# A change to a kernel

A Trainium2 kernel in Tile. Each change is traced through the code before it is run; then its result is given, and at the end why.

## The inputs

From the reference program:

~~~python
D_MODEL = 1024
BATCH = 1
SEQ = 1024
DEPTH = 2
DEC_BATCH = 8
DEC_SEQ = 8
PAST_LEN = 1024
PAGE_SIZE = 128
N_META = 16
CONV_WIDTH = 4
CHUNK = 64
BLOCK = 128
FRONT_PAD = BLOCK - N_META
DN_HEADS = 4
DN_DK = 128
DN_DV = 128
DN_QK = DN_HEADS * DN_DK
DN_V = DN_HEADS * DN_DV
DN_CONV = 2 * DN_QK + DN_V
SSM_HEADS = 4
SSM_HEADDIM = 64
SSM_GROUPS = 2
SSM_STATE = 128
SSM_INNER = SSM_HEADS * SSM_HEADDIM
SSM_BC = SSM_GROUPS * SSM_STATE
SSM_CONV = SSM_INNER + 2 * SSM_BC
SWA_Q_HEADS = 4
SWA_KV_HEADS = 2
SWA_HEAD_DIM = 64
SWA_Q = SWA_Q_HEADS * SWA_HEAD_DIM
SWA_KV = SWA_KV_HEADS * SWA_HEAD_DIM
WINDOW = 128
ROPE_THETA = 10000.0
D_MIX = DN_V + SSM_INNER + SWA_Q
D_FF = -(-8 * D_MODEL // (3 * 256)) * 256
IN_WIDTHS = (DN_CONV, DN_V, DN_HEADS, DN_HEADS, SSM_CONV, SSM_INNER, SSM_HEADS, SWA_Q, SWA_KV, SWA_KV)
D_IN = sum(IN_WIDTHS)
kernel_name = "hymba_style_deltanet_ssd_swa_decoder_step"
~~~

The reference program's inputs, by name, type and shape:

~~~text
x_prompt: float32 [1, 1024, 1024]
x_sample: float32 [8, 8, 1024]
state_dn: float32 [2, 8, 4, 128, 128]
state_dn_conv: float32 [2, 8, 3, 1536]
state_ssm: float32 [2, 8, 4, 64, 128]
state_ssm_conv: float32 [2, 8, 3, 768]
cache_swa_k: float32 [2, 8, 128, 2, 64]
cache_swa_v: float32 [2, 8, 128, 2, 64]
meta_tokens: float32 [16, 1024]
w_in: float32 [2, 1024, 3596]
dn_conv_w: float32 [2, 4, 1536]
dn_a_log: float32 [2, 4]
dn_dt_bias: float32 [2, 4]
dn_norm_w: float32 [2, 128]
ssm_conv_w: float32 [2, 4, 768]
ssm_conv_b: float32 [2, 768]
ssm_a_log: float32 [2, 4]
ssm_dt_bias: float32 [2, 4]
ssm_d: float32 [2, 4]
ssm_norm_w: float32 [2, 256]
swa_sinks: float32 [2, 4]
w_out: float32 [2, 1024, 1024]
g_pre_mix: float32 [2, 1024]
g_post_mix: float32 [2, 1024]
g_pre_ffn: float32 [2, 1024]
g_post_ffn: float32 [2, 1024]
w_ffn_in: float32 [2, 1024, 5632]
w_ffn_out: float32 [2, 2816, 1024]
~~~

## The kernel

This version passes the check below. Parts that the changes do not touch are left out, as marked.

~~~python
from contextlib import ExitStack
import numpy as np
import concourse.bass as bass
import concourse.tile as tile
from concourse import mybir
F32 = mybir.dt.float32
F16 = mybir.dt.float16
I32 = mybir.dt.int32
AF = mybir.ActivationFunctionType
ALU = mybir.AluOpType
AX = mybir.AxisListType
PSUM = bass.MemoryType.PSUM
DRAM = bass.MemoryType.DRAM
DEPTH = 2
NT = 9
NTOK = 1104
D = 1024
NF = 22
WS = 128.0
XS = 4.0
DS = 1.0 / (WS * XS)
GROUPS = ((0, 384), (384, 384), (768, 336))
RW = 1131
HT = NTOK // 2
CH = ((0, 256), (256, 296))
HB = ((0, 512), (1696, 1184))
HS = 0.5 * DS * DS * XS
# ... lines 28 to 33 stand in the diff
    f = np.float32
    ar = np.arange
    j = ar(128)
    seg = np.concatenate([ar(64) // 8, np.full(16, 8)])
# ... lines 38 to 67 left out
    inv = (10000.0 ** (-ar(32) / 32.0)).astype(f)
# ... lines 69 to 93 left out
NG = 23
NOW = -1.0
class Plan:
# ... lines 97 to 99 left out
        self.clk = dict.fromkeys("TVSGD", 0.0)
        self.wr = {}
        self.done = {}
        self.banks, self.start, self.acc = {}, {}, {}
        self.tasks = []
        self.last = 0.0
    @staticmethod
    def box(a):
        row, pn = a.ap[0]
        lo = a.offset % row if row else a.offset
        p0 = a.offset // row if row else 0
        hi = lo + 1 + sum((n - 1) * s for s, n in list(a.ap)[1:])
# ... lines 112 to 189 left out
    def mark(self, *keys):
        for key in keys:
            self.done[key] = self.last
    def add(self, prio, gen):
        self.tasks.append([prio, 0.0, None, gen])
        self.tasks.sort(key=lambda x: x[0])
    def run(self, *until):
        done = self.done
# ... lines 198 to 238 left out
def build(tc, A, depth=DEPTH):
    nc = tc.nc
    P = Plan()
    V, S, G, T, DQ = (P.engine(e, k) for e, k in ((nc.vector, "V"), (nc.scalar, "S"), (nc.gpsimd, "G"),
                                                 (nc.tensor, "T"), (nc.sync, "D")))
    dma = DQ.dma_start
    mark, done = P.mark, P.done
    es = ExitStack()
    def pool(name, bufs=1, space=None, stack=es, **k):
        if space is not None:
            k["space"] = space
        if stack is not es:
            k["reuse_waits"] = "tile"
        return stack.enter_context(tc.tile_pool(name=name, bufs=bufs, **k))
    def act(out, in_, func=AF.Copy, **k):
        S.activation(out=out, in_=in_, func=func, **k)
    def stt(out, a, s, b, op0, op1):
        V.scalar_tensor_tensor(out, a, s, b, op0=op0, op1=op1)
    def tt(out, a, b, op):
        n = 1
        for x in out.shape[1:]:
            n *= x
        t = {k: max(P.clk[k], P.clk["T"]) + P.RATE[k][0] * n for k in "VG"}
        (V if t["V"] <= t["G"] else G).tensor_tensor(out, a, b, op=op)
# ... lines 263 to 267 left out
    MUL, ADD, SUB, MAX = ALU.mult, ALU.add, ALU.subtract, ALU.max
# ... lines 269 to 271 left out
    wp = pool("w", 3)
    xnp = pool("xn")
    sm = pool("small", 2)
    abp = pool("ab", 2)
    bigp = pool("big", NG)
    psd = pool("psd", 2, PSUM)
    psm = pool("psm", 1, PSUM)
    drp = pool("dram", 1, DRAM)
# ... lines 280 to 287 left out
    MHALF, HALF = (cpool.tile([128, NT], F32, name=n) for n in ("mhalf", "half"))
    G.memset(MHALF, -0.5)
    G.memset(HALF, 0.5)
    ident, U, U8, ONES, OB8, SEGM = (K32(n) for n in ("ident", "u", "u8", "ones", "ob8", "segm"))
# ... lines 292 to 298 stand in the diff
        t = psm.tile([128, 512], F32, tag=tag, bufs=n, name="ps_" + tag)
        P.take(tag, n, t)
        return t
    def v4(p):
        return p.rearrange("p (a c) -> p a c", a=4)
    alt = [0]
    def pd(wide=False):
        if wide:
            alt[0] += 1
            k = alt[0] // 2 % 3
            if k:
                return PS("o" if k == 1 else "inv")
        return psd.tile([128, 512], F32, tag="d", name="pd")
    live = [0]
    def room(n):
        return lambda: live[0] + n <= NG
    def hold(n=1):
        live[0] += n
        assert live[0] <= NG, live[0]
    def free(n=1):
        live[0] -= n
    def big(shape, dt, name):
        return bigp.tile(shape, dt, tag="g", name=name)
    def later(key, fn, n=0):
        def g():
            yield (key,)
            fn()
# ... lines 326 to 332 stand in the diff
    def want(key, src, n, where):
        queue.append((key, src, n, where))
    took, split = [0], [0]
    seven = [False]
    def load7(my, key, src):
        r = []
        seven[0] = True
        for z in range(2):
            yield lambda: wfree["raw"] > 0
            wfree["raw"] -= 1
            r.append(rawp.tile([128, 1024], F32, tag="raw", name="raw"))
# ... lines 344 to 347 left out
        for k in range(4):
            yield lambda: split[0] == my and ("ffn", key[1]) in done and wfree["w2"] + wfree["w"] > 0
            where = "w2" if wfree["w2"] else "w"
            wfree[where] -= 1
            w = (w2p[0] if where == "w2" else wp).tile([128, 2, 1024], F16, tag=where, name="wsp")
# ... lines 353 to 360 left out
            elif k == 1:
# ... lines 362 to 365 left out
                tt(c, c, a, SUB)
            elif k == 2:
                yield from put(0, b)
                yield from put(1, d)
                wfree["raw"] += 1
            else:
                yield from put(0, c)
                wfree["raw"] += 1
                split[0] += 1
# ... lines 375 to 380 stand in the diff
            if wfree["raw"] == 0 or took[0] == len(queue) or seven[0]:
                continue
            my = took[0]
            took[0] += 1
            key, src, n, where = queue[my]
            if where == "s":
                yield from load7(my, key, src)
                continue
# ... lines 389 to 407 stand in the diff
                hold()
# ... lines 409 to 419 stand in the diff
    def drop(key):
        w, where = slab.pop(key)
        if where == "g":
            free()
        else:
            wfree[where] += 1
    def first_load(s):
        key = ("wA", 0, s)
        hold(2)
        raw = big([128, 1024], F32, "raw")
# ... lines 430 to 434 left out
        slab[key] = (w, "g")
# ... lines 436 to 441 left out
    def rsqrt(x, C, n, mul, add, tag):
        y = sm.tile([128, n], F32, tag="rq_y" + tag, name="rqy")[:C]
        G.tensor_scalar(y, x, mul, add, op0=MUL, op1=ADD)
        yield None
        power(y, y, -0.5)
        yield None
        return y
    def squares(x, C, i, dst, ss, halves=False):
# ... lines 450 to 459 left out
    def norm_t(xt, C, i, gb, dst, xs, tag, halves=False):
        ss = sm.tile([128, 1], F32, tag="ss" + tag, name="ss")
        squares(xt, C, i, dst, ss, halves)
        yield None
        r = yield from rsqrt(ss[:C], C, 1, 1.0 / (D * XS * XS), EPS / (XS * XS), tag)
        stt(xs[:C], xt[:C], r, gb[:C], MUL, MUL)
        yield None
        for hf in range(2):
            yield "tr" if hf == 0 else "ch"
            p = v4(PS("tr" if hf == 0 else "ch"))
            for a in range(4):
                T.transpose(p[:, a, :C], xs[:C, (hf * 4 + a) * 128:(hf * 4 + a + 1) * 128], ident[:C, :C])
            hi, lo = (dst[:, hf * 4:hf * 4 + 4, z] for z in range(2))
            pc = p[:, :, :C]
            if halves and i == 8:
                hi, lo = (t.rearrange("p k (s c) -> p k s c", s=2)[:, :, :, 512:] for t in (hi, lo))
                pc = pc.rearrange("p k (s c) -> p k s c", s=2)
            else:
                o = at2(i) if halves else i * 128
                hi, lo = (t[:, :, o:o + C] for t in (hi, lo))
            act(hi, pc)
            V.tensor_tensor(lo, pc, hi, op=SUB)
            yield NOW if hf == 0 else None
    def post_norm(C, gb, xt, m, i, dst, halves=False):
        ss = sm.tile([128, 1], F32, tag="ss2", name="ss2")
        squares(m, C, i, dst, ss, halves)
        yield None
        tt(m[:C], m[:C], gb[:C], MUL)
        r = yield from rsqrt(ss[:C], C, 1, 1.0 / D, EPS, "p")
        stt(xt[:C], m[:C], r, xt[:C], MUL, ADD)
        yield None
# ... lines 491 to 494 left out
    def mm3x(out, xh, xl, wh, wl, first, last):
        T.matmul(out, lhsT=xh, rhs=wh, start=first, stop=False)
        T.matmul(out, lhsT=xh, rhs=wl, start=False, stop=False)
        T.matmul(out, lhsT=xl, rhs=wh, start=False, stop=last)
    def dense_ws(p, w, xn, g):
        g0, gn = g
        for kt in range(8):
# ... lines 502 to 505 left out
    def dense_tok(p, X, ws, i, n, kts=range(8)):
        C = tsz(i)
        for kt in kts:
# ... lines 509 to 512 left out
            xh, xl = X(kt, 0, i * 128, C), X(kt, 1, i * 128, C)
# ... lines 514 to 529 left out
    def put_mixed(mx, c0, n, ps, p0=0, pn=128, view=None):
        hi = mx[p0:p0 + pn, 0, c0:c0 + n]
        lo = mx[p0:p0 + pn, 1, c0:c0 + n]
        if view is not None:
            hi, lo = view(hi), view(lo)
        act(hi, ps, scale=XS)
        stt(lo, ps, XS, hi, MUL, SUB)
    def seqv(a):
        return a.rearrange("p (b s) -> p b s", b=8)
    class Layer:
        pass
    LY = [Layer() for _ in range(depth + 1)]
    for l, L in enumerate(LY[:depth]):
# ... lines 543 to 549 stand in the diff
        for s in range(0 if l else 4, 4):
            want(("wA", l, s), A["wtA"][l, s].rearrange("p a b -> p (a b)"), 1024, "g")
        for s in range(4):
            want(("wB", l, s), A["wtB"][l, s].rearrange("p a b -> p (a b)"), 536, ("xn", l, 6))
        for ci in list(range(16, 22)) + [h * 4 + t for h in range(4) for t in (1, 0, 2, 3)]:
            want(("wf", l, ci), A["wf"][l, ci].rearrange("p a b -> p (a b)"), 1024, "w")
        for s in range(8):
            want(("wo", l, s), A["wo"][l, s].rearrange("p a b -> p (a b)"), 1024, ("proj", l) if s > 2 else "w")
        for c in range(NF):
            src = [A["wfi"][l, 2 * c + z].rearrange("p a b -> p (a b)") for z in range(2)]
            if c < NPL:
                for z in range(2):
# ... lines 562 to 588 stand in the diff
        hold()
        tm = big([128, 2, 512], F32, "tm")
        xv = L.xn2.rearrange("p (b k) z (s c) -> s b p k z c", b=2, s=2)
        def put(d, f):
            act(d[:, :, 0], f)
            tt(d[:, :, 1], f, d[:, :, 0], SUB)
        def part(x, q):
            return x[:, :, :, q * 128:min(q * 128 + 128, HT)]
# ... lines 597 to 599 left out
        for q in it:
            f, g = temps(q)
            a11, a12, a21, a22 = (part(xv[s, b], q) for s in range(2) for b in range(2))
# ... lines 603 to 620 left out
        for q in own:
            f, g = temps(q)
            a11, a21 = part(xv[0, 0], q), part(xv[1, 0], q)
# ... lines 624 to 632 left out
    def dense():
        for L in LY[:depth]:
# ... lines 635 to 678 left out
            for h in range(4):
# ... lines 680 to 683 left out
                key = ("wf", l, h * 4 + 3)
# ... lines 685 to 704 left out
            for hf in range(2):
                yield tuple(wo[hf * 4:hf * 4 + 4])
                for i in part:
# ... lines 708 to 711 left out
                    for q in range(2):
                        a = abp.tile([128, 256], F32, tag="a", name="mo")
                        act(a[:C], p[:C, q * 256:q * 256 + 256], scale=DS)
                        key = ("mo", l, i, hf, q)
# ... lines 716 to 722 left out
            L.xn2 = xnp.tile([128, 8, 2, NTOK], F16, tag="xn", name="xn")
            mark(("gains", l))
            for i in range(NT):
# ... lines 726 to 734 left out
                xt = big([128, D], F32, "xt")
# ... lines 736 to 738 left out
                for hf in range(2):
                    p = pd()
                    ws = wo[hf * 4:hf * 4 + 4]
# ... lines 742 to 745 left out
                    else:
                        yield from dense_tok(p, mx, ws, i, 512)
                        act(ms, p[:C], scale=DS)
# ... lines 749 to 751 left out
                P.add(1, out_post(L, i, m, xt))
            for k in wo:
                drop(k)
            free(8)
            P.add(0, when([("xn2", l, i) for i in range(NT)], lambda: free(2)))
# ... lines 757 to 766 stand in the diff
                    pgu = []
                    for gu in range(2):
                        p = pd(True)[:, :gn]
                        pgu.append(p)
                        for kt in range(8):
                            o = gu * 512 + kt % 4 * 128
                            w = slab[wk[kt // 4]][0]
                            mm3(p, w[:, 0, o:o + 128], w[:, 1, o:o + 128], L.xn2[:, kt, 0, g0:g0 + gn],
                                L.xn2[:, kt, 1, g0:g0 + gn], kt == 0, kt == 7)
                            yield NOW
# ... lines 777 to 786 stand in the diff
                        drop(w)
                    mark(("hid", l, c))
                if c == NPL - 1:
                    mark(("plain", l, k))
            yield room(1)
            hold()
            U = big([128, 2, HT], F32, "U")
            xv = L.xn2.rearrange("p (b k) z (s c) -> s b p k z c", b=2, s=2)
# ... lines 795 to 804 stand in the diff
                    w = slab[("wi", l, c, sl)][0][:, o]
                    p = [PS(t) if t != "d" else psd.tile([128, 512], F32, tag="d", name="pd") for t in
                         (("d", "d"), ("inv", "inv"), ("o", "o"), ("tr", "ch"))[turn % 4]]
                    turn += 1
                    for kt in range(4):
                        wh, wl = (w[:, z * 512 + kt * 128:z * 512 + kt * 128 + 128] for z in range(2))
                        x = ops[n][:, kt]
                        for z in range(2):
                            for q, (c0, cn) in zip(p, CH):
                                T.matmul(q[:, :cn], lhsT=wh, rhs=x[:, z, c0:c0 + cn], start=kt + z == 0, stop=False)
                        for q, (c0, cn) in zip(p, CH):
                            T.matmul(q[:, :cn], lhsT=wl, rhs=x[:, 0, c0:c0 + cn], start=False, stop=kt == 3)
                        if kt < 3:
                            yield NOW
                    if o or sl == 3:
# ... lines 820 to 826 stand in the diff
                        elif n == 2:
                            V.tensor_tensor(b1, q, ua, op=ADD)
                            a = abp.tile([128, 384], F32, tag="a", name="a")[:, :cn]
                            act(a, b1, AF.Tanh, scale=DS * 0.5)
                            stt(b1, a, 1.0, b1, ADD, MUL)
# ... lines 832 to 893 stand in the diff
        for i in it:
            C = tsz(i)
            yield room(1)
            hold()
            xt = big([128, D], F32, "xt")
            dma(xt[:C], A["x"][i * 128:i * 128 + C, :])
            yield None
            yield (("gb0",),)
            yield from norm_t(xt, C, i, L.gb0, L.xn, xt, "n")
# ... lines 903 to 907 left out
        V.tensor_reduce(nm, s, axis=AX.X, op=MAX)
        V.tensor_tensor(nm, nm, sink, op=MAX)
        es_ = sm.tile([128, 4], F32, tag="es" + tag, name="es")[:C, :H]
        V.tensor_tensor(es_, sink, nm, op=SUB)
# ... lines 912 to 918 left out
        V.tensor_tensor(dn, dn, es_, op=ADD)
# ... lines 920 to 1061 left out
        o1 = swp.tile([128, 2, 128], F32, name="o1")
# ... lines 1063 to 1067 left out
        V.tensor_tensor(o2, o2, rd.unsqueeze(2).to_broadcast([128, 2, 64]), op=MUL)
# ... lines 1069 to 1078 left out
        q7, q8 = L.qkv[3][:, 1, :], L.qkv[4][:, 0, :]
# ... lines 1080 to 1101 left out
        act(e12, e12, AF.Exp, scale=-1.0)
# ... lines 1103 to 1106 left out
        V.tensor_tensor(s12, s12, e12, op=MUL)
        V.tensor_tensor(q12, s12, s12, op=MUL)
# ... lines 1109 to 1117 left out
        L.dt = s12[:, :, 8:12]
# ... lines 1119 to 1131 left out
        L.gc, L.E, L.gl, L.gls = gc, E, gl, gls
# ... lines 1133 to 1154 left out
        V.tensor_tensor(dec, gt, gc, op=SUB)
# ... lines 1156 to 1169 left out
        key = ("wf", l, ci)
# ... lines 1171 to 1225 left out
        act(lt, lt, AF.Exp, scale=-1.0)
        mk = U[:, None, :] if C == 128 else U8[:80, None, :]
        G.tensor_tensor(lt, lt, mk.to_broadcast([C, n, C]), op=MUL)
    QUADS = ((0, 1, 2, 3), (4, 5, 6, 7), (8,))
# ... lines 1230 to 1232 left out
    def dn_x(L, h, nm):
        def then(u, tmp):
            l, H = L.l, L.HS[h]
            X = H[nm] = {"u": u, "c": compact(u, L.gp.tile([128, 80], F32, tag="c" + nm, bufs=3, name="c" + nm))}
# ... lines 1237 to 1241 left out
            a = L.gp.tile([128, NT], F32, tag="ss" + nm, bufs=3, name="ss" + nm)
# ... lines 1243 to 1260 left out
            b2, d2 = (L.gp.tile([128, NT], F32, tag=n, bufs=3, name=n) for n in ("b2", "d2"))
# ... lines 1262 to 1294 left out
            G.tensor_tensor(M, M, H["b2"][:C, b[0]:b[0] + n].unsqueeze(2).to_broadcast([C, n, C]), op=MUL)
# ... lines 1296 to 1374 left out
    def dn_prep(L):
        l, gc = L.l, L.gc
        for h in range(4):
            H = L.HS[h]
            for b in PAIRS:
# ... lines 1380 to 1383 left out
                X = big([128, 4, 2, 128], F32, "prep")
# ... lines 1385 to 1516 left out
    def dn_gate(L, h, qd, b, og):
        l, dnp, H = L.l, L.dnp, L.HS[h]
        C, n = tsz(b[0]), len(b)
        yield (("og", l, h, qd), ("sz", l, h))
        if qd == 0:
            L.mixed[h] = big([128, 2, NTOK], F16, "mixed")
        sso = sm.tile([128, 4], F32, tag="sso", name="sso")
        src = og
# ... lines 1525 to 1531 stand in the diff
        vts(eq[:C, :n], H["ssq"][:C, b[0]:b[0] + n], EPS, EPS * 128 * 128, ADD, MUL)
        yield None
        V.tensor_tensor(sso[:C, :n], sso[:C, :n], eq[:C, :n], op=ADD)
        f = yield from rsqrt(sso[:C, :n], C, n, 1.0 / 128, 0.0, "o")
        for k0 in range(0, n, 2):
            m = min(2, n - k0)
            on = dnp.tile([128, 2, 128], F32, tag="on", bufs=2, name="on")
            V.tensor_tensor(on[:C, :m], src[:C, k0:k0 + m], f[:, k0:k0 + m].unsqueeze(2).to_broadcast([C, m, 128]),
# ... lines 1540 to 1547 left out
            c0 = (b[0] + k0) * 128
            g_ = dnp.tile([128, 2, 128], F32, tag="on", bufs=2, name="g_")[:, :m, :C]
            szv = H["sz"][:, c0:c0 + m * C].rearrange("p (a c) -> p a c", a=m)
            V.tensor_tensor(g_, p[:, :m, :C], szv, op=MUL)
            hi, lo = (L.mixed[h][:, z, c0:c0 + m * C].rearrange("p (a c) -> p a c", a=m) for z in range(2))
# ... lines 1553 to 1565 left out
        def r2(tag, bufs=1):
# ... lines 1567 to 1610 left out
    def ssm_seq(L):
# ... lines 1612 to 1621 left out
        for i in range(NT):
# ... lines 1623 to 1679 left out
            if i == 8:
                mark(("hT", l))
                later(("hT", l), lambda: dma(A["ssm_p"][l], h2))
                for g in range(2):
# ... lines 1684 to 1706 left out
                    later(("hs", l, g), lambda g=g: dma(A["ssm_s"][l, g], hs[g]), 1)
                    yield None
                free()
            yield None
        yield (("ssm", l, 7), ("ssm", l, 8))
        free(6)
        mark(("ssmend", l))
    def ssm_gate(L, i, y, nwy):
        l, C = L.l, tsz(i)
# ... lines 1716 to 1722 stand in the diff
        r = yield from rsqrt(ss[:C], C, 2, 1.0 / 128, EPS, "y")
        yg = y[:C].rearrange("p (g r) d -> p g (r d)", g=2)
        V.tensor_tensor(yg, yg, r.unsqueeze(2).to_broadcast([C, 2, 128]), op=MUL)
        yield None
        if i == 0:
            for g in range(2):
                L.mixed[4 + g] = big([128, 2, NTOK], F16, "mixed")
# ... lines 1730 to 1733 left out
        for g in range(2):
            hi, lo = (L.mixed[4 + g][:, z, i * 128:i * 128 + C] for z in range(2))
            act(hi, pt_[:, g * 128:g * 128 + C], scale=nwy[:, g:g + 1])
            stt(lo, pt_[:, g * 128:g * 128 + C], nwy[:, g:g + 1], hi, MUL, SUB)
        mark(("ssm", l, i))
        yield None
    def out_post(L, i, m, xt):
        l, C = L.l, tsz(i)
        yield (("out", l, i), ("gains", l))
        yield from post_norm(C, L.gpo, xt, m, i, L.xn2, True)
        dma(xd[2 * l][i * 128:i * 128 + C, :], xt[:C])
        yield from norm_t(xt, C, i, L.gpf, L.xn2, m, "x", True)
# ... lines 1746 to 1781 stand in the diff
        for n, shp in (("cw", [128, 18, 5]), ("vec", [128, 28]), ("nw", [128, 3])):
            t = lpool.tile(shp, F32, tag="lp_" + n, name="lp_" + n)
            dma(t, A[n][l])
            setattr(L, n, t)
        yield room(2)
        hold(2)
        L.csw = []
        for n in ("csa", "csb"):
            L.csw.append(big([128, A[n].shape[1]], F32, n))
# ... lines 1791 to 1797 left out
        act(L.cw, L.cw, scale=0.5)
        L.nwd = sm.tile([128, 1], F32, tag="nwd", name="nwd")
# ... lines 1800 to 1804 left out
    L = LY[0]
    L.xn = xnp.tile([128, 8, 2, NTOK], F16, tag="xn", name="xn")
    hold()
    for L in LY[:depth]:
        order_loads(L)
    L = LY[0]
    it = iter(range(NT))
    L.gb0 = big([128, D], F32, "gb0")
# ... lines 1813 to 1829 left out
    for L in LY[:depth]:
        l = L.l
        mx_st = ExitStack()
        L.gp = pool("gp", 1, stack=mx_st)
        L.coll = L.gp.tile([128, 18, 27], F32, tag="coll", bufs=1, name="coll")
        mark(("gp", l))
        sub = ExitStack()
        L.swp = pool("swa", 1, stack=sub)
# ... lines 1838 to 1842 left out
        sub = ExitStack()
        L.ssp = pool("ssm", 1, stack=sub)
        it = iter(range(NT))
# ... lines 1846 to 1850 left out
        sub = ExitStack()
        L.dnp = pool("dn", 2, stack=sub)
        it = iter([(h, b) for h in range(4) for b in QUADS])
# ... lines 1854 to 1860 left out
        dma(A["cso"][l], L.coll)
        sub.close()
        mx_st.close()
        sub = ExitStack()
        w2p[0] = pool("w2", 3, stack=sub)
        wfree["w2"] = 3
        sst = ExitStack()
        L.stp = pool("st", 1, stack=sst)
        L.st = L.stp.tile([128, 3, 4, 2, HT], F16, name="st")
# ... lines 1870 to 1888 stand in the diff
OUTS = {
    "y": (NTOK, D), "dn_p": (DEPTH, 4, 128, 128), "dn_s": (DEPTH, 4, 128, 8, 128),
    "cso": (DEPTH, 128, 18, 27), "ssm_p": (DEPTH, 128, 256), "ssm_s": (DEPTH, 2, 128, 8, 128),
    "k_p": (DEPTH, 128, 128), "v_p": (DEPTH, 128, 128), "k_s": (DEPTH, 8, 128, 128), "v_s": (DEPTH, 8, 128, 128),
}
def prep(inp):
    a = {k: np.asarray(v) for k, v in inp.items()}
    f = np.float32
    L = a["w_in"].shape[0]
    c = np.ascontiguousarray
    o = {}
    o["x"] = np.concatenate([a["meta_tokens"], a["x_prompt"][0, :1008], a["x_sample"].reshape(64, D),
                             a["x_prompt"][0, 1008:]], 0)
    w = a["w_in"].reshape(L, 8, 128, -1)
    o["wf"] = c(np.stack([w[..., s:s + 128].transpose(0, 2, 1, 3) for s in IN_TILES], 1))
    wq = w[..., 3084:3340].reshape(L, 8, 128, 2, 2, 64).swapaxes(3, 4).reshape(L, 8, 128, 256)
    o["wtA"] = c(np.concatenate([wq, w[..., 3340:3596]], -1).reshape(L, 4, 2, 128, 512).transpose(0, 1, 3, 2, 4))
    wb = np.concatenate([w[..., 2824:3080], w[..., 2048:2056], w[..., 3080:3084]], -1)
    o["wtB"] = c(wb.reshape(L, 4, 2, 128, 268).transpose(0, 1, 3, 2, 4))
    wo = a["w_out"].reshape(L, 4, 2, 128, 2, 512)
# ... lines 1909 to 1915 stand in the diff
    cwt = np.concatenate([cwt, cb], 1)
    o["cw"] = c(cwt.reshape(L, 5, 18, 128).transpose(0, 3, 2, 1))
    vec = np.concatenate([np.zeros((L, 4), f), a["dn_dt_bias"], a["ssm_dt_bias"], a["dn_a_log"], a["ssm_a_log"],
                          a["ssm_d"], a["swa_sinks"]], 1)
    o["vec"] = c(np.broadcast_to(vec[:, None], (L, 128, 28)))
    o["snk"] = c(np.broadcast_to(a["swa_sinks"][:, None, :, None], (L, 4, 4, 8)).reshape(L, 128, 1))
    o["nw"] = c(np.stack([a["dn_norm_w"], a["ssm_norm_w"][:, :128], a["ssm_norm_w"][:, 128:]], 2))
    st = np.concatenate([a["state_dn_conv"], a["state_ssm_conv"]], 3)
    o["cst"] = c(st.reshape(L, 8, 3, 18, 128).transpose(0, 3, 4, 1, 2))
# ... lines 1925 to 1931 left out
def post(r, L=DEPTH):
# ... lines 1933 to 1941 left out
    return tuple(c(t) for t in (
        yp, ys, r["dn_p"][:, None], cp[..., :1536], sp, cp[..., 1536:],
        r["k_p"].reshape(L, 1, 128, 2, 64), r["v_p"].reshape(L, 1, 128, 2, 64),
        r["dn_s"].transpose(0, 3, 1, 2, 4), cS[..., :1536], sS, cS[..., 1536:],
        r["k_s"].reshape(L, 8, 128, 2, 64), r["v_s"].reshape(L, 8, 128, 2, 64)))
def make(arrays, depth=DEPTH):
    import concourse.bacc as bacc
    nc = bacc.Bacc("TRN2", target_bir_lowering=False, num_devices=1)
    A = {n: nc.dram_tensor(n, a.shape, mybir.dt.from_np(a.dtype), kind="ExternalInput").ap()
         for n, a in arrays.items()}
    for n, s in OUTS.items():
        A[n] = nc.dram_tensor(n, s, F32, kind="ExternalOutput").ap()
# ... lines 1954 to 1962 left out
~~~

## The check

Each version is built for the chip and then run in the instruction-level simulator with its race detector on. The run must end, and the outputs must be finite and agree with the reference within bounds. A version can fail by a data race, a semaphore race, a deadlock, NaN or inf, wrong values, a read of memory that it has not written, or a refusal by the build. The simulator fills memory that was never written with NaN and refuses most reads of bytes that still belong to an earlier tile. Tile gives a tile its slot at its first write; tiles of one tag take their slots in the order in which the code first writes them, while other ready work may be reordered; a deadlock over slots is found when the kernel is built.

## Change 1, to the kernel above

~~~diff
--- before.py
+++ after.py
@@ -28,6 +28,9 @@
 NPL = 3
 NPT = 3
 EPS = 1e-6
+FSEQ = (1, 2, 5, 6, 3, 7, 4)
+FW = {1: (0, 0), 2: (1, 0), 5: (0, 1), 6: (1, 1), 3: (1, 1), 7: (0, 0), 4: (1, 0)}
+FT = ((0, 2, 1, 3), (4, 6, 5, 7))
 def tsz(i):
     return 128 if i < 8 else 80
 def const_arrays():
@@ -292,7 +295,6 @@
     id16 = K16("ident")
     zd = drp.tile([depth, NTOK, 256], F32, name="zd")
     od = drp.tile([depth, NT, 128, D], F32, name="od")
-    md = drp.tile([depth, NT, 128, 768], F32, name="md")
     xd = [drp.tile([NTOK, D], F32, name=f"xd{i}") for i in range(2 * depth)]
     def PS(tag):
         n = {"tr": 1, "inv": 2, "ch": 1, "o": 2}[tag]
@@ -326,7 +328,7 @@
             free(n)
             mark((key, "st"))
         P.add(0, g())
-    wfree = {"w": 3, "w2": 0, "f": 0, "raw": 2}
+    wfree = {"w": 3, "w2": 0, "raw": 2}
     w2p = [None]
     slab = {}
     queue = []
@@ -375,6 +377,16 @@
             slab[key + (k,)] = (w, where)
             mark(key + (k,))
             yield NOW
+    def tchain(l, s):
+        return LY[l].tcx[:, s * 2048:s * 2048 + (2048 if s < 5 else 1024)].bitcast(F32)
+    def winograd_t(key, raw):
+        t = tchain(*key[1::2])
+        n = key[2]
+        if n < 7 and n > 4:
+            V.tensor_tensor(t, raw, t, op=SUB)
+            return t
+        V.tensor_tensor(raw, *((t, raw) if n == 7 else (raw, t)), op=SUB)
+        return raw
     def loader():
         while True:
             yield lambda: wfree["raw"] > 0 and took[0] < len(queue) and not seven[0]
@@ -389,19 +401,28 @@
             wfree["raw"] -= 1
             raw = rawp.tile([128, 1024], F32, tag="raw", name="raw")[:, :n]
             dma(raw, src)
+            if where == "t" and key[2] == 5:
+                yield (("tc", key[1]),)
+                dma(tchain(*key[1::2]), A["wfo"][key[1], 0, 0, :, 2 * key[3]:2 * key[3] + n // 512, :]
+                    .rearrange("p a b -> p (a b)"))
             yield None
             def avail():
                 if split[0] != my:
                     return False
+                if where == "t":
+                    return ("ffn", key[1]) in done and (
+                        wfree["w2"] > 0 if key[2] != 4 or key[3] == 5 else live[0] < NG)
                 if where == "f":
-                    return ("ffn", key[1]) in done and wfree["w2"] + wfree["w"] + wfree["f"] > 0
+                    return ("ffn", key[1]) in done and wfree["w2"] + wfree["w"] > 0
                 if where == "w":
                     return wfree["w"] > 0
                 return live[0] < NG and (where == "g" or where in done)
             yield avail
             yield P.clk["V"]
             if where == "f":
-                where = "w2" if wfree["w2"] else "w" if wfree["w"] else "f"
+                where = "w2" if wfree["w2"] else "w"
+            elif where == "t":
+                where = "g" if key[2] == 4 and key[3] < 5 else "w2"
             elif where != "w":
                 where = "g"
             if where == "g":
@@ -409,11 +430,16 @@
             else:
                 wfree[where] -= 1
             split[0] += 1
-            pl, tag = {"g": (bigp, "g"), "f": (bigp, "g"), "w": (wp, "w"), "w2": (w2p[0], "w2")}[where]
+            pl, tag = {"g": (bigp, "g"), "w": (wp, "w"), "w2": (w2p[0], "w2")}[where]
+            x = raw
+            if key[0] == "w2" and key[2] not in (1, 2, 3):
+                x = winograd_t(key, raw)
             w = pl.tile([128, 2, n], F16, tag=tag, name="wsp")
-            act(w[:, 0, :n], raw, scale=WS)
-            stt(w[:, 1, :n], raw, WS, w[:, 0, :n], MUL, SUB)
+            act(w[:, 0, :n], x, scale=WS)
+            stt(w[:, 1, :n], x, WS, w[:, 0, :n], MUL, SUB)
             wfree["raw"] += 1
+            if key[0] == "w2" and key[2:] == (4, 5):
+                mark(("tcend", key[1]))
             slab[key] = (w, where)
             mark(key)
             yield NOW
@@ -543,7 +569,7 @@
         L.l, L.first, L.last = l, l == 0, l == depth - 1
         L.mixed, L.qkv, L.sw, L.kT, L.qT, L.sx, L.SS = {}, [], {}, {}, {}, {}, {}
         L.HS = [{"D": {}, "X": {}} for _ in range(4)]
-        L.hid = []
+        L.hp, L.S2 = [], {}
         L.KSW = lambda n, L=L: L.csw[OSW[n][0]][:, OSW[n][1]:OSW[n][1] + OSW[n][2]]
     def order_loads(L):
         l = L.l
@@ -562,27 +588,71 @@
                     want(("wi", l, c, z), src[z], 1024, "f")
             else:
                 want(("wi", l, c), src, 1024, "s")
-        for qd in range(4):
-            for s in range(6):
-                k = 4 if s < 5 else 2
-                want(("w2", l, qd, s), A["wfo"][l, qd, :, 4 * s:4 * s + k, :].rearrange("p a b -> p (a b)"),
-                     k * 256, "f")
+        items = [(n, s) for n in FSEQ[:5] for s in range(6)]
+        items += [x for s in range(7) for x in ((7, s), (4, s - 1)) if 0 <= x[1] < 6]
+        for n, s in items:
+            r, c = FW[n]
+            k = 2 if s < 5 else 1
+            want(("w2", l, n, s), A["wfo"][l, r, c, :, 2 * s:2 * s + k, :].rearrange("p a b -> p (a b)"),
+                 k * 512, "t")
     def load_g(l, k, t):
         dma(t, A["gains"][l, k:k + 1, :].partition_broadcast(128))
         return t
-    def put_hid(L, c, h, k, a, tail):
-        if tail:
-            d = L.hid[c][:, 1024:1184].rearrange("p (z s c) -> p z s c", z=2, s=2)[:, :, h]
-            a = a[:, 256:]
-        else:
-            o = HB[h][k]
-            d = L.hid[c][:, o:o + 512].rearrange("p (z c) -> p z c", z=2)
-            a = a[:, :256]
-        act(d[:, 0], a)
-        tt(d[:, 1], a, d[:, 0], SUB)
-    def hid_at(L, c, z, i):
-        o = 1024 + z * 80 if i == 8 else HB[i % 2][i // 4] + z * 256 + i // 2 % 2 * 128
-        return L.hid[c][:, o:o + tsz(i)]
+    def hid_out(L, c, h, k):
+        (x, y), o = L.hp[c // 2], c % 2 * HT
+        if k == 0:
+            return [(x[:, o + h * 256:o + h * 256 + 256], 0, 256)]
+        if h == 0:
+            return [(y[:, o:o + 296], 0, 296)]
+        return [(y[:, o + 296:o + HT], 0, 256), (x[:, o + 512:o + HT], 256, 40)]
+    def hid_new(L):
+        L.hp.append(tuple(big([128, RW], F32, "hid") for _ in range(2)))
+    def quarters(L, k):
+        x, y = L.hp[k]
+        for j in range(2):
+            yield x[:, j * HT:j * HT + 512].rearrange("p (h c) -> p h c", h=2)
+        for j in range(2):
+            v = y[:, j * HT:j * HT + HT]
+            yield bass.AP(v.tensor, v.offset, [list(v.ap[0]), [296, 2], [1, 256]])
+    def hid_sums(L):
+        l = L.l
+        yield (("wi", l, NF - 1, 3),)
+        for n in FSEQ:
+            for q in range(6):
+                ks = range(2 * q, min(2 * q + 2, NF // 2))
+                yield tuple(("hid", l, c) for k in ks for c in (2 * k, 2 * k + 1))
+                yield lambda: wfree["w"] > 0
+                wfree["w"] -= 1
+                w = L.S2[n, q] = wp.tile([128, 2, 2, 512], F16, tag="w", name="hsp")
+                for k in ks:
+                    yield P.clk["V"]
+                    a11, a12, a21, a22 = quarters(L, k)
+                    if n == 5:
+                        V.tensor_tensor(a21, a21, a22, op=ADD)
+                    elif n == 6:
+                        V.tensor_tensor(a21, a21, a11, op=SUB)
+                    elif n == 3:
+                        V.tensor_tensor(a12, a12, a21, op=SUB)
+                    elif n == 7:
+                        V.tensor_tensor(a21, a22, a21, op=SUB)
+                    x = {1: a11, 2: a12, 5: a21, 6: a21, 3: a12, 7: a21, 4: a22}[n]
+                    hi, lo = (w[:, k % 2, z].rearrange("p (h c) -> p h c", h=2) for z in range(2))
+                    act(hi, x)
+                    V.tensor_tensor(lo, x, hi, op=SUB)
+                    if n in (3, 4):
+                        free()
+                mark(("S2", l, n, q))
+    def hid_tails(L):
+        l = L.l
+        yield (("tc", l),)
+        for k in range(NF // 2):
+            for h, (x, o) in enumerate(zip(L.hp[k][::-1], (256, 512))):
+                x = x[:, :2 * HT].rearrange("p (j c) -> p j c", j=2)[:, :, o:o + 40]
+                hi, lo = (L.tl[:, k, :, z, h * 40:h * 40 + 40] for z in range(2))
+                act(hi, x)
+                V.tensor_tensor(lo, x, hi, op=SUB)
+            mark(("tl", l, k))
+            yield None
     def combos(L, it, own):
         l = L.l
         yield room(1)
@@ -757,10 +827,10 @@
             yield (("ffn", l),)
             for k, c in [(k, c) for k in range(2) for c in range(NPL)]:
                 wk = [("wi", l, c, z) for z in range(2)]
-                if k == 0:
-                    yield room(1)
-                    hold()
-                    L.hid.append(big([128, 2 * NTOK], F16, "hid"))
+                if k == 0 and c % 2 == 0:
+                    yield room(2)
+                    hold(2)
+                    hid_new(L)
                 for h in range(2):
                     yield tuple(wk) + tuple(("xn2", l, i) for i in (4 * k + h, 4 * k + h + 2, 8 * k))
                     g0, gn = h * HT + CH[k][0], CH[k][1]
@@ -777,10 +847,8 @@
                     a = abp.tile([128, 384], F32, tag="a", name="a")[:, :gn]
                     act(a, pgu[0], AF.Tanh, scale=DS * 0.5)
                     stt(a, a, 1.0, pgu[0], ADD, MUL)
-                    stt(a, a, HS, pgu[1], MUL, MUL)
-                    put_hid(L, c, h, k, a, 0)
-                    if k:
-                        put_hid(L, c, h, k, a, 1)
+                    for o, c0, cn in hid_out(L, c, h, k):
+                        stt(o, a[:, c0:c0 + cn], HS, pgu[1][:, c0:c0 + cn], MUL, MUL)
                     yield NOW
                 if k:
                     for w in wk:
@@ -795,10 +863,10 @@
             ops = {1: xv[0, 0], 2: xv[0, 1], 3: L.st[:, 2], 4: xv[1, 1], 5: L.st[:, 0], 6: L.st[:, 1], 7: xv[1, 0]}
             turn = 0
             for c in range(NPL, NF):
-                yield room(1)
-                hold()
-                hd = big([128, 2 * NTOK], F16, "hid")
-                L.hid.append(hd)
+                if c % 2 == 0:
+                    yield room(2)
+                    hold(2)
+                    hid_new(L)
                 for n, (sl, o) in ((1, (0, 0)), (2, (0, 1)), (6, (1, 0)), (5, (1, 1)), (7, (2, 0)), (3, (2, 1)),
                                    (4, (3, 0))):
                     yield (("wi", l, c, sl),) + tuple(({6: "S1", 7: "S3"}[n], l, q) for q in range(5) if n > 5)
@@ -820,7 +888,7 @@
                         drop(("wi", l, c, sl))
                     for k, (q, (c0, cn)) in enumerate(zip(p, CH)):
                         q = q[:, :cn]
-                        b1, b2 = (hd[:, b:b + 2 * cn].bitcast(F32) for b in ((0, 512)[k], (1696, 1104)[k]))
+                        b1, b2 = hid_out(L, c, 0, k)[0][0], hid_out(L, c, 1, k)
                         ua, ub = U[:, 0, c0:c0 + cn], U[:, 1, c0:c0 + cn]
                         if n == 1:
                             act(ua, q)
@@ -832,62 +900,98 @@
                         elif n == 6:
                             V.tensor_tensor(ua, q, ua, op=ADD)
                         elif n == 5:
-                            act(b2, q)
-                            G.tensor_tensor(ub, ua, b2, op=ADD)
+                            for o, o0, on in b2:
+                                act(o, q[:, o0:o0 + on])
+                                G.tensor_tensor(ub[:, o0:o0 + on], ua[:, o0:o0 + on], o, op=ADD)
                         elif n == 7:
                             V.tensor_tensor(ua, q, ua, op=ADD)
-                            G.tensor_tensor(b2, ua, b2, op=ADD)
+                            for o, o0, on in b2:
+                                G.tensor_tensor(o, ua[:, o0:o0 + on], o, op=ADD)
                         elif n == 3:
                             V.tensor_tensor(ub, q, ub, op=ADD)
-                            stt(ub, ub, HS, b1, MUL, MUL)
-                            put_hid(L, c, 0, k, ub, 0)
+                            stt(b1, ub, HS, b1, MUL, MUL)
                         else:
                             V.tensor_tensor(ua, q, ua, op=ADD)
                             a = abp.tile([128, 384], F32, tag="a", name="a")[:, :cn]
                             act(a, ua, AF.Tanh, scale=DS * 0.5)
                             stt(a, a, 1.0, ua, ADD, MUL)
-                            stt(ua, a, HS, b2, MUL, MUL)
-                            put_hid(L, c, 1, k, ua, 0)
+                            for o, o0, on in b2:
+                                stt(o, a[:, o0:o0 + on], HS, o, MUL, MUL)
                             if k:
-                                put_hid(L, c, 0, k, ub, 1)
-                                put_hid(L, c, 1, k, ua, 1)
                                 mark(("hid", l, c))
                     yield NOW
-            wfree["f"] = 1
             yield tuple(("hid", l, c) for c in range(NF))
-            mark(("hids", l))
-            for qd in range(4):
-                ws = [("w2", l, qd, s) for s in range(6)]
-                for i in range(NT):
-                    C = tsz(i)
-                    if i == 0:
-                        yield tuple(ws[:2])
-                    if qd == 3 and i > 2:
-                        yield (("mt", l, i - 3),)
-                    p = pd(True)
-                    for kt in range(NF):
-                        if i == 0 and kt % 4 == 0:
-                            yield (ws[kt // 4],)
-                        w = slab[ws[kt // 4]][0]
-                        o = (kt % 4) * 256
-                        mm3x(p[:C, :256], hid_at(L, kt, 0, i), hid_at(L, kt, 1, i),
-                             w[:, 0, o:o + 256], w[:, 1, o:o + 256], kt == 0, kt == NF - 1)
-                        if kt % 3 == 2:
+            free()
+            L.tcx = xnp.tile([128, 16 * NTOK], F16, tag="xn", name="tcx")
+            L.tl = L.tcx[:, 11264:14784].rearrange("p (k j z c) -> p k j z c", k=11, j=2, z=2)
+            L.q8 = [L.tcx[:, o:o + 1024].bitcast(F32) for o in (14784, 15808)]
+            mark(("tc", l), ("hids", l))
+            yield (("fp", l),)
+            hold()
+            L.m = {i: big([128, D], F32, "m") if i == 7 else L.fp.tile([128, D], F32, tag="m", bufs=7, name="m")
+                   for i in range(8)}
+            for n in FSEQ:
+                bk = [psd.tile([128, 512], F32, tag="d", name="pd") for _ in range(2)] + [PS("o") for _ in range(2)]
+                for g in ((0,), (1,), (2,), (3,), (4, 5)):
+                    yield tuple((x, l, n, q) for x in ("w2", "S2") for q in g)
+                    ks = range(2 * g[0], min(2 * g[-1] + 2, NF // 2))
+                    for t in (0, 2, 1, 3, 4):
+                        if t == 4:
+                            if n not in (1, 2, 5, 3):
+                                continue
+                            yield tuple(("tl", l, k) for k in ks)
+                            if len(bk) == 4:
+                                bk.append(PS("inv")[:80])
+                        p = bk[t]
+                        for k in ks:
+                            w, x = slab["w2", l, n, k // 2][0], L.S2[n, k // 2]
+                            o = k % 2 * 512
+                            if t < 4:
+                                xh, xl = (x[:, k % 2, z, t * 128:t * 128 + 128] for z in range(2))
+                            else:
+                                xh, xl = (L.tl[:, k, n in (2, 3), z] for z in range(2))
+                            mm3x(p, xh, xl, w[:, 0, o:o + 512], w[:, 1, o:o + 512],
+                                 k == 0, k == NF // 2 - 1)
                             yield NOW
-                        if i == NT - 1 and (kt % 4 == 3 or kt == NF - 1):
-                            drop(ws[kt // 4])
-                        if qd == 3 and i == NT - 1:
-                            free()
-                    if qd < 3:
-                        mq = abp.tile([128, 256], F32, tag="a", name="mq")
-                        act(mq[:C], p[:C, :256], scale=DS)
-                        key = ("mq", l, i, qd)
-                        mark(key)
-                        later(key, lambda i=i, C=C, mq=mq, qd=qd: dma(md[l, i, :C, qd * 256:qd * 256 + 256], mq[:C]))
-                    else:
-                        L.mq[i] = L.fp.tile([128, 256], F32, tag="mq", bufs=3, name="mq")
-                        act(L.mq[i][:C], p[:C, :256], scale=DS)
-                        mark(("fo", l, i))
+                        if g[-1] < 5:
+                            continue
+                        if t == 4:
+                            if n == 1:
+                                act(L.q8[0][:80], p, scale=DS)
+                            elif n == 2:
+                                stt(L.q8[1][:80], p, DS, L.q8[0][:80], MUL, ADD)
+                            elif n == 5:
+                                stt(L.q8[0][:80], p, DS, L.q8[0][:80], MUL, ADD)
+                            else:
+                                yield room(1)
+                                hold()
+                                m = L.m[8] = big([128, D], F32, "m")
+                                act(m[:80, :512], L.q8[1][:80])
+                                stt(m[:80, 512:], p, DS, L.q8[0][:80], MUL, ADD)
+                                mark(("fo", l, 8))
+                            continue
+                        (e0, e1), (o0, o1) = ([L.m[f[t]][:, z * 512:z * 512 + 512] for z in range(2)] for f in FT)
+                        if n == 1:
+                            act(e1, p, scale=DS)
+                        elif n == 2:
+                            stt(e0, p, DS, e1, MUL, ADD)
+                        elif n == 5:
+                            act(o1, p, scale=DS)
+                        elif n == 6:
+                            stt(o0, p, DS, e1, MUL, ADD)
+                            V.tensor_tensor(o1, o0, o1, op=ADD)
+                        elif n == 3:
+                            stt(e1, p, DS, o1, MUL, ADD)
+                            mark(("fo", l, FT[0][t]))
+                        elif n == 7:
+                            stt(o1, p, DS, o1, MUL, ADD)
+                            stt(o0, p, DS, o0, MUL, ADD)
+                        else:
+                            stt(o0, p, DS, o0, MUL, ADD)
+                            mark(("fo", l, FT[1][t]))
+                    for q in g:
+                        drop(("w2", l, n, q))
+                        wfree["w"] += 1
                     yield NOW
         mark(("dense", l))
     def norm0(L, it):
@@ -1525,7 +1629,7 @@
         if C != 128:
             src = dnp.tile([128, 2, 128], F32, tag="on", bufs=2, name="on")
             V.tensor_tensor(src[:C, 0], og[:C, 0], H["qs"][:C], op=ADD)
-        jk = sm.tile([128, 128], F32, tag="jk", bufs=1, name="jk")
+        jk = sm.tile([128, 128], F16, tag="jk", bufs=1, name="jk")
         for k in range(n):
             act(jk[:C], src[:C, k], AF.Square, accum_out=sso[:C, k:k + 1])
         eq = sm.tile([128, 4], F32, tag="eq", name="eq")
@@ -1716,7 +1820,7 @@
         yield (("y", l, i),) + ((("ssm", l, i - 2),) if i > 1 else ())
         yf = y[:C].rearrange("p h d -> p (h d)")
         ss = sm.tile([128, 2], F32, tag="ssy", name="ssy")
-        jk = sm.tile([128, 128], F32, tag="jk", bufs=1, name="jk")
+        jk = sm.tile([128, 128], F16, tag="jk", bufs=1, name="jk")
         for g in range(2):
             act(jk[:C], yf[:, g * 128:g * 128 + 128], AF.Square, scale=0.5 * DS, accum_out=ss[:C, g:g + 1])
         yield None
@@ -1746,36 +1850,48 @@
         free(2)
         mark(("xn2", l, i))
     def ffn_post(L, it):
-        l, fp = L.l, L.fp
-        yield (("hids", l),)
+        l = L.l
+        yield (("fp", l),)
         for i in it:
             C = tsz(i)
-            if i > 1:
-                yield (("fp", l, i - 2), (("x", l, i - 2), "st"))
+            yield (("fo", l, i),)
             if i == 0:
-                L.gq = load_g(l, 3, fp.tile([128, D], F32, tag="gb", bufs=1, name="gb"))
-                if not L.last:
-                    L.gn = load_g(l + 1, 0, fp.tile([128, D], F32, tag="gb2", bufs=1, name="gb2"))
-                    LY[l + 1].xn = xnp.tile([128, 8, 2, NTOK], F16, tag="xn", name="xn")
+                yield room(2)
+                hold(2)
+                L.gq = load_g(l, 3, big([128, D], F32, "gb"))
+                L.jk = big([128, D], F32, "jk")
                 mark(("gain2", l))
-            yield tuple((("mq", l, i, q), "st") for q in range(3)) + (("gain2", l),)
-            mt = fp.tile([128, D], F32, tag="mt", name="mt")
-            dma(mt[:C, 0:768], md[l, i, :C, :])
-            xt = fp.tile([128, D], F32, tag="xt", bufs=2, name="xt")
+            yield (("gain2", l),)
+            yield room(1)
+            hold()
+            xt = big([128, D], F32, "xt")
             dma(xt[:C], xd[2 * l][i * 128:i * 128 + C, :])
-            yield (("fo", l, i),)
-            V.tensor_copy(mt[:C, 768:1024], L.mq[i][:C])
-            mark(("mt", l, i))
-            yield from post_norm(C, L.gq, xt, mt, i, L.xn2 if L.last else LY[l + 1].xn)
+            m = L.m[i]
+            ss = sm.tile([128, 1], F32, tag="ss2", name="ss2")
+            act(L.jk[:C], m[:C], AF.Square, accum_out=ss[:C])
+            yield None
+            V.tensor_tensor(m[:C], m[:C], L.gq[:C], op=MUL)
+            r = yield from rsqrt(ss[:C], C, 1, 1.0 / D, EPS, "p")
+            stt(xt[:C], m[:C], r, xt[:C], MUL, ADD)
+            yield None
             key = ("x", l, i)
             mark(key)
             later(key, lambda i=i, C=C, xt=xt:
                   dma((A["y"] if L.last else xd[2 * l + 1])[i * 128:i * 128 + C, :], xt[:C]))
             if not L.last:
-                yield from norm_t(xt, C, i, L.gn, LY[l + 1].xn, mt, "n")
+                if i == 0:
+                    yield room(1)
+                    hold()
+                    L.gn = load_g(l + 1, 0, big([128, D], F32, "gb2"))
+                    yield (("tcend", l), ("fo", l, 8))
+                    LY[l + 1].xn = xnp.tile([128, 8, 2, NTOK], F16, tag="xn", name="xn")
+                    mark(("gain3", l))
+                yield (("gain3", l),)
+                yield from norm_t(xt, C, i, L.gn, LY[l + 1].xn, m, "n")
                 mark(("xn", l + 1, i))
+            yield ((key, "st"),)
+            free(1 + (i > 6))
             mark(("fp", l, i))
-        mark(("fpend", l, i % 2))
     def setup(L):
         l = L.l
         yield (("wA", 0, 3) if L.first else ("dense", l - 1),)
@@ -1870,19 +1986,21 @@
         it = iter(range(5))
         P.add(2, combos(L, it, (0, 2, 4)))
         P.add(2, combos(L, it, (1, 3)))
+        P.add(2, hid_sums(L))
+        P.add(2, hid_tails(L))
         mark(("ffn", l))
         P.run(("hids", l))
         sst.close()
-        L.fp = pool("ffn", 2, stack=sub)
-        L.mq = {}
+        L.fp = pool("ffn", 1, stack=sub)
+        mark(("fp", l))
         if not L.last:
             P.add(1, setup(LY[l + 1]))
-        it = iter(range(NT))
+        it = iter((0, 1, 2, 3, 8, 4, 5, 6, 7))
         P.add(0, ffn_post(L, it))
         P.add(0, ffn_post(L, it))
         P.run(("dense", l), *(x for i in range(NT) for x in (("fp", l, i), (("x", l, i), "st"))))
-        wfree["w2"] = wfree["f"] = 0
-        free()
+        wfree["w2"] = 0
+        free(2 if L.last else 3)
         sub.close()
     P.run()
     es.close()
@@ -1909,7 +2027,7 @@
     o["wo"] = c(wo.transpose(0, 4, 1, 3, 2, 5).reshape(L, 8, 128, 2, 512))
     wi = a["w_ffn_in"].reshape(L, 2, 4, 128, 2, NF, 128)
     o["wfi"] = c(wi.transpose(0, 5, 1, 3, 4, 2, 6).reshape(L, 2 * NF, 128, 8, 128))
-    o["wfo"] = c(a["w_ffn_out"].reshape(L, NF, 128, 4, 256).transpose(0, 3, 2, 1, 4))
+    o["wfo"] = c(a["w_ffn_out"].reshape(L, NF // 2, 2, 128, 2, 512).transpose(0, 2, 4, 3, 1, 5))
     o["gains"] = c(np.stack([a["g_pre_mix"], a["g_post_mix"], a["g_pre_ffn"], a["g_post_ffn"]], 1))
     cwt = np.concatenate([a["dn_conv_w"], a["ssm_conv_w"]], 2)
     cb = np.concatenate([np.zeros((L, 1, 1536), f), a["ssm_conv_b"][:, None]], 2)
~~~

### Trace

1. Hunks in order.
- Constants: FSEQ, FW, FT.
- DRAM `md` goes. `wfree["f"]` goes.
- New `tchain` and `winograd_t` use `L.tcx`. The loader gains kind "t", an extra DMA and the mark `tcend`.
- `L.hp` and `L.S2` replace `L.hid`. w2 is queued as 7×6 slabs.
- New `hid_out`, `hid_new`, `quarters`, `hid_sums`, `hid_tails`; they touch tags "g" and "w".
- Dense, plain and fast parts: hid becomes fp32 pairs.
- Output product: banks d, d, o, o, inv; tiles `m`; `q8`.
- `jk` becomes F16 twice.
- `ffn_post`: gb, xt, gb2 move to tag "g", and a new jk is allocated there.
- Driver: pool "ffn" with bufs 1, a new tile order, `free(2 if L.last else 3)`. `wfo` gets a new layout.

2. Hidden layout. HT = 552. `hid_out` with k=0 writes `x[o+h*256 : +256]`. With k=1, h=0 it writes `y[o:o+296]`. With k=1, h=1 it writes y[o+296:o+552] and x[o+512:o+552]. Half h=0 holds tiles 0,2,4,6 and 40 tail columns; h=1 holds 1,3,5,7 and 40. So x holds 0,2,1,3 and y holds 4,6,5,7, which is FT. With `o = c%2*HT` the last column is 1104, within RW = 1131. `quarters` reads y as [296,2],[1,256], columns 0..255 and 296..551, so the h=0 tail at 256..295 is skipped. All four views are [128,2,256], as are `hi` and `lo`.

3. Are pairs always present? Plain c=0 makes hp[0], c=2 makes hp[1], c=3 is odd and reuses hp[1], and c=4,6,…,20 make nine more: 11 pairs, 22 slots. With U that is 23 = NG, the old total. Frees: n=3 gives 11, n=4 gives 11. U is freed by the bare `free()` after the hids, so live is 22 and m[7]'s `hold()` makes 23, so the assertion holds.

4. Algebra of the sums. n=5: a21 = A21+A22 = S1. n=6: a21 = S1−A11 = S2. n=3: a12 = A12−S2 = S4. n=7: a21 = A22−S2 = A11−A21 = S3. n=4: A22. Each overwritten quarter was consumed beforehand (a12 by n=2, a21 by none).

5. Weights. `wfo` becomes [L, parity, column half, 128, 11, 512], and parity matches c%2. n=1 takes B11, n=2 B21. For n=5 the chain is filled with B11 by the added DMA, and t = B12−B11. n=6: t = B22−t = T2. n=3 takes raw B22. n=7: t−raw with raw at FW[7] = (0,0) gives T2−B11 = B22−B12. n=4: B21−T2 = −T4. Sizes: `key[1::2]` is (l, s); s<5 gives 1024 fp32, s=5 gives 512, equal to `raw[:, :n]`.

6. Outputs. n=1 e1=P1; n=2 e0=P1+P2; n=5 o1=P5; n=6 o0=P1+P6, o1=o0+P5; n=3 e1=P3+o1 = C12; n=7 o1+=P7 (C22), o0+=P7; n=4 o0 adds A22(−T4), C21. All four quadrants agree, and `fo` is marked after the final write of each tile. Even and odd row marks follow FT.

7. Tile 8. The tail operand uses parity `n in (2, 3)`: n=1 gives A1·B11; n=2 adds A2·B21; n=5 gives A1(B12−B11), and adding q8[0] leaves A1·B12; n=3 adds A2·B22. The bool index is an int in Python; whether the AP indexer objects is not printed. Tail reads use y at 256 and x at 512 for both parities, stored at h*40, the order of tile 8's halves. Those columns are never altered by `hid_sums`.

8. Can x be reused before the tails are read? It is freed in the n=3 sums. Those need "w" slots that only dense returns, and dense's n=1 pass waits for `("tl", l, k)` of every k. That closes it.

9. `tcx`: 16·1104 = 17664 elements, the size of xn. Chains end at 11264, tl takes 3520 up to 14784, and q8 takes 1024 each up to 16832. All are disjoint. It is allocated after every hid, so after the last `L.xn2` read in program order. The next xn waits `("tcend", l), ("fo", l, 8)`. (4,5) is the last chain user since the queue ends …(7,5),(4,4),(4,5), and splits go in order with no yield between `split[0] += 1` and the mark. First reads of the chain follow the B11 DMA of the same s.

10. Does a loader hang on `tc` while holding raw? The hids need only wi slabs, which are all queued earlier. w2 slabs n=1,2 precede n=5. S2 takes "w" only after `("wi", l, NF-1, 3)` is loaded, and the next layer's wf loads stand behind wB, which waits for xn of tile 6. No cycle.

11. "g" after n=3's sums: y 11, m7, m8, gb, jk, gb2, two xt, slabs (4,0..4) 5: total 23, within NG. The wA loads of the next layer can take 4 only after (4,5). If they come first, `ffn_post` waits, but the n=4 sums need only "w" and free 11. m8's `room(1)` comes before that. Freed: xt 1 each, m7 and m8 through `i > 6`, gb/jk/gb2 by `free(3)`, two in the last layer. Balanced.

12. PSUM: five accumulation groups open at once lie in five separate one-bank tiles (two d, two o, one inv). The Trainium skill's PSUM page says a `first_mm` clears only its own bank and quadrants, so they do not disturb each other. The 80-row tail has its own bank. `norm_t` uses tr and ch, so no slot cycle.

13. Engines: `G.tensor_tensor(ub…, ua…, o)` has only SBUF operands. Each stt has one PSUM input. Matmul writes [128,512] fp32, one bank.

14. `jk` F16: does the sum lose precision or overflow? The ScalarE tables page of the Trainium skill says the accumulator adds the fp32 results, so the F16 element is only scratch. The ssm input is scaled by 0.5*DS first. The dn values are unscaled, with ordinary sizes given EPS is added to `ssq`. No later read of `jk` appears.

15. Space: old ffn pool 4096+4096+2·4096+2·4096+3·1024 = 27648 B; new 7·4096 = 28672 B, which is 1024 more. `jk` gives back 256, if no unseen user keeps it F32. st took 3·4·2·552·2 = 26496 B. Whether the "g" slots already held 4524 B before the change depends on unseen tiles of width RW; the total cannot be formed, so growth of at least 768 B remains an open risk.

16. Removed waits: the `mq`/`mt` waits served `md`, which is gone. xt's reuse is now held by `yield ((key, "st"),)` before `free`. The xd read follows out_post's write.

17. Weighing: no fault was found. The riskiest new access is the reuse of the xn slot by `tcx` and back, closed by `tcend` with `fo` 8. The remaining doubts are the bool index, the 768 B growth and planner lines left out. The forecast is a pass.

Verdict before the run: it passes the check (chance of passing: 77 in 100).

### Result

The version passed the check.

## Why change 1 passed

A near version read memory that it had not written, or went out of bounds:

~~~text
RuntimeError: Attempt to read data for sbuf tensor m_13930 (id: 1110) accessed memory that's potentially conflicting with
  - st_7801 (line 1985, 
~~~

From that version to this one:

~~~diff
--- before.py
+++ after.py
@@ -971,5 +971,5 @@
                                 mark(("fo", l, 8))
                             continue
-                        (e0, e1), (o0, o1) = ((L.m[f[t]][:, z * 512:z * 512 + 512] for z in range(2)) for f in FT)
+                        (e0, e1), (o0, o1) = ([L.m[f[t]][:, z * 512:z * 512 + 512] for z in range(2)] for f in FT)
                         if n == 1:
                             act(e1, p, scale=DS)
~~~

The easiest place to break was the line that names the output halves. The passing form is `([L.m[f[t]][:, z * 512:z * 512 + 512] for z in range(2)] for f in FT)`. The square brackets build each pair while `f` still holds its own row of `FT`.

In the near version the inner parentheses make lazy generators. Unpacking the outer one runs it to its end before either inner one is read. By then `f` is `FT[1]` for both, so `e0, e1` are the same halves as `o0, o1`.

All writes meant for tiles 0, 2, 1 and 3 then land in 4, 6, 5 and 7, yet `mark(("fo", l, FT[0][t]))` is still issued. `ffn_post` therefore goes on to read an `L.m[i]` that nothing wrote. The message fits: a read of `m_13930` meets bytes of `st_7801`, and the "ffn" pool is opened just after `sst.close()` releases `L.st`. The reader is likely `act(L.jk[:C], m[:C], AF.Square, ...)`, since the message does not name the instruction.

The deciding rule is Python's late binding, seen in the code. The checker's rule against reading an earlier tile's bytes exposes it.

With the list, every half of tiles 0 to 7 is written before its `fo` mark.

On a chip. No chip run of this version is shown, and a pass in the simulator leaves that open.

The trace in hindsight. Step 6 decided it: it followed all seven products into `e0, e1, o0, o1`. It took for granted, though, that those names meant four different halves, and never tested the unpacking line.

Step 4, "Each overwritten quarter was consumed beforehand", is contradicted by its own parenthesis: a21 has no earlier reader; the n=5 sum that overwrites it is its first.

Step 13, "Each stt has one PSUM input": several have none, such as `stt(b1, ub, HS, b1, MUL, MUL)`; the true bound is at most one.

Step 16, "the `mq`/`mt` waits served `md`": the wait for `("mt", l, i - 3)` served the three SBUF slots of `L.mq[i]`, which `V.tensor_copy` read before `mark(("mt", l, i))`. Those tiles are gone too, so its removal is harmless.

The result settles the bool index of step 7 and the space doubt of step 15: both were accepted. Step 15's saving on `jk`, and whether its "g" width was already there before the change, rested on left-out lines.

To carry over. When a change unpacks nested comprehensions into tile views, check whether the inner one is a list or a lazy generator, and which value its outer loop variable holds when it is read.
